# A change to a kernel

A Trainium2 kernel in Tile for eight cores. Each change is traced through the code before it is run; then its result is given, and at the end why.

## The inputs

From the reference program:

~~~python
D_MODEL = 1024
BATCH = 1
SEQ = 2048
DEPTH = 1
D_MIX = D_MODEL
D_POOL = D_MIX // 2
POOL_WINDOWS = (2, 4, 8, 16)
N_POOL_GROUPS = len(POOL_WINDOWS)
POOL_GROUP = D_POOL // N_POOL_GROUPS
D_CONV = D_MIX - D_POOL
CONV_WIDTH = 3
D_PROJ = D_POOL + 3 * D_CONV
N_EXPERTS = 16
N_EXPERT_GROUPS = 4
EXPERTS_PER_GROUP = N_EXPERTS // N_EXPERT_GROUPS
TOP_K = 2
D_EXPERT = D_MODEL // 2
EXPERT_BLOCK = 128
ALPHA = float((2 * DEPTH) ** 0.25)
BETA = float((8 * DEPTH) ** -0.25)
LN_EPS = 1e-5
kernel_name = "hybrid_pool_conv_grouped_moe_deepnorm"
_drawn_inputs = setup_float32
def setup_float32(seed: int = 0) -> dict:
    key = jax.random.key(0)
    ks = jax.random.split(key, 20)
    f32 = jnp.float32
    nrm = lambda k, shape: jax.random.normal(k, shape, f32)
    return {
        "x": nrm(ks[0], (BATCH, SEQ, D_MODEL)),
        "ln_in_g": 1.0 + 0.02 * nrm(ks[1], (D_MODEL,)),
        "ln_in_b": 0.02 * nrm(ks[2], (D_MODEL,)),
        "w_in": nrm(ks[3], (DEPTH, D_MODEL, D_PROJ)) * D_MODEL ** -0.5,
        "pool_w": nrm(ks[4], (DEPTH, N_POOL_GROUPS, POOL_GROUP, POOL_GROUP)) * POOL_GROUP ** -0.5,
        "pool_scale": 1.0 + 0.1 * nrm(ks[5], (DEPTH, D_POOL)),
        "conv_w": nrm(ks[6], (DEPTH, CONV_WIDTH, D_CONV)) * CONV_WIDTH ** -0.5,
        "conv_b": 0.02 * nrm(ks[7], (DEPTH, D_CONV)),
        "w_out": nrm(ks[8], (DEPTH, D_MIX, D_MODEL)) * (D_MIX ** -0.5 * BETA),
        "ln1_g": 1.0 + 0.02 * nrm(ks[9], (DEPTH, D_MODEL)),
        "ln1_b": 0.02 * nrm(ks[10], (DEPTH, D_MODEL)),
        "w_router": nrm(ks[11], (D_MODEL, N_EXPERTS)) * D_MODEL ** -0.5,
        "router_bias": 0.01 * nrm(ks[12], (N_EXPERTS,)),
        "exp_w1": nrm(ks[13], (DEPTH, N_EXPERTS, D_MODEL, D_EXPERT)) * D_MODEL ** -0.5,
        "exp_w3": nrm(ks[14], (DEPTH, N_EXPERTS, D_MODEL, D_EXPERT)) * D_MODEL ** -0.5,
        "exp_w2": nrm(ks[15], (DEPTH, N_EXPERTS, D_EXPERT, D_MODEL)) * (D_EXPERT ** -0.5 * BETA),
        "ln2_g": 1.0 + 0.02 * nrm(ks[16], (DEPTH, D_MODEL)),
        "ln2_b": 0.02 * nrm(ks[17], (DEPTH, D_MODEL)),
    }
def setup_float32(seed=0):
    import zlib
    import numpy as np
    out = dict(_drawn_inputs(seed))
    spreads = {}
    factors = {}
    for name, (base, spread) in spreads.items():
        noise = np.random.default_rng([zlib.crc32(name.encode()), seed]).standard_normal(out[name].shape)
        drawn = base * np.exp(spread * noise) if base else spread * noise
        out[name] = __import__('jax').numpy.asarray(drawn.astype(out[name].dtype))
    for name, factor in factors.items():
        out[name] = (out[name] * factor).astype(out[name].dtype)
    return out
def setup_inputs():
    return {k: jnp.asarray(v).astype(jnp.bfloat16) for k, v in setup_float32(0).items()}
~~~

## The kernel

This version passes the check below.

~~~python
import contextlib
import numpy as np
import concourse.bass as bass
from concourse import mybir
from concourse.replica_groups import get_cc_xor_peer_info
BF = mybir.dt.bfloat16
F32 = mybir.dt.float32
I32 = mybir.dt.int32
ALU = mybir.AluOpType
ACT = mybir.ActivationFunctionType
AX = mybir.AxisListType
G8 = [list(range(8))]
P = 128
D = 1024
T = 256
H = 16
TH = T + H
C = 48
NB = C // 16
SW = 8 * C + 2
NE = 16
ALPHA = float(2 ** 0.25)
EPS = 1e-5
WINS = (2, 4, 8, 16)
RSQRT_MAGIC = 1597463007.0
def input_shard_spec():
    return {}
def core_table():
    tab = np.zeros((8, P, 65), np.float32)
    for c in range(8):
        tab[c, :, 64] = 0.0 if c == 0 else 1.0
        for g, w in enumerate(WINS):
            for i in range(16):
                n = min(i + 1, w) if c == 0 else w
                tab[c, :, g * 16 + i] = 1.0 / n
    return tab
def const_tables():
    ident = np.eye(P, dtype=np.float32)
    su = np.triu(np.ones((P, P), np.float32), 1)
    ones = np.ones((P, P), np.float32)
    iota1 = np.tile(np.arange(1, C + 1, dtype=np.float32), (P, 1))
    tri = np.zeros((4, 4), np.float32)
    for e in range(4):
        for o in range(4):
            tri[e, o] = 1.0 if o < e else 0.0
    tri = np.tile(tri.reshape(1, 16), (P, 1))
    gk = np.tile(np.array([4, 3, 2, 1], np.float32), (P, 1))
    bits = np.array([ALPHA], np.float32).view(np.uint32)
    hi = float((bits & np.uint32(0xFFFF0000)).view(np.float32)[0])
    return np.concatenate([ident, su, ones, iota1, tri, gk, ident * hi, ident * (ALPHA - hi)], axis=1).astype(np.float32)
def kernel(tc, ins, outs):
    nc = tc.nc
    V = nc.vector
    out = outs[0]
    NCON = 5 * P + C + 20
    ctab = nc.inline_tensor(core_table(), name="core_tab")
    ktab = nc.inline_tensor(const_tables(), name="const_tab")
    with contextlib.ExitStack() as st:
        pw = st.enter_context(tc.sbuf_pool(name="wts", bufs=1))
        pc = st.enter_context(tc.sbuf_pool(name="consts", bufs=1))
        pa = st.enter_context(tc.sbuf_pool(name="acts", bufs=1))
        sb3 = st.enter_context(tc.sbuf_pool(name="stage", bufs=3))
        wk = st.enter_context(tc.sbuf_pool(name="work", bufs=2))
        pp = st.enter_context(tc.psum_pool(name="ps", bufs=2))
        x = ins["x"]
        xb = pa.tile([P, 6, D], BF, name="xb", tag="xb")
        xt = xb[:, 0:2]
        xn = xb[:, 2:4]
        xh = xb[:H, 4]
        xnh = xb[:H, 5]
        vec0 = pc.tile([16, P], BF, name="vec0")
        nc.sync.dma_start(out=vec0[0:8, :], in_=ins["ln_in_g"][:].rearrange("(k p) -> k p", p=P))
        nc.sync.dma_start(out=vec0[8:16, :], in_=ins["ln_in_b"][:].rearrange("(k p) -> k p", p=P))
        pid = nc.sync.partition_id()
        con = pc.tile([P, NCON], BF, name="con")
        nc.gpsimd.dma_start(out=con[:], in_=ktab[:, :])
        vecs = pc.tile([36, P], BF, name="vecs")
        row = 0
        for nm, n in (("ln1_g", 8), ("ln1_b", 8), ("pool_scale", 4), ("conv_w", 12), ("conv_b", 4)):
            a = ins[nm]
            if nm == "conv_w":
                src = a[0].rearrange("w (k p) -> (w k) p", p=P)
            else:
                src = a[0].rearrange("(k p) -> k p", p=P)
            nc.gpsimd.dma_start(out=vecs[row:row + n, :], in_=src)
            row += n
        ident = con[:, 0:P]
        su = con[:, P:2 * P]
        ones = con[:, 2 * P:3 * P]
        iota1 = con[:, 3 * P:3 * P + C]
        tri = con[:, 3 * P + C:3 * P + C + 16]
        gk = con[:, 3 * P + C + 16:3 * P + C + 20]
        alpha_hi = con[:, 3 * P + C + 20:4 * P + C + 20]
        alpha_lo = con[:, 4 * P + C + 20:5 * P + C + 20]
        idf = pc.tile([P, P], F32, name="idf")
        nc.sync.dma_start(out=xh, in_=x[0, bass.ds(((pid + 7) % 8) * T + (T - H), H), :])
        nc.sync.dma_start(out=xt[:, 0, :], in_=x[0, bass.ds(pid * T, P), :])
        nc.sync.dma_start(out=xt[:, 1, :], in_=x[0, bass.ds(pid * T + P, P), :])
        tab = pc.tile([P, 65], F32, name="tab")
        nc.sync.dma_start(out=tab[:], in_=ctab[bass.ds(pid, 1), :, :].rearrange("o p f -> p (o f)"))
        win = pw.tile([P, 8, 2048], BF, name="win", tag="big")
        wsrc = ins["w_in"][0].rearrange("(k p) f -> p k f", p=P)
        poolw = pc.tile([P, 4, P], BF, name="poolw")
        for lo in (0, 1536, 1024, 512):
            nc.sync.dma_start(out=win[:, :, lo:lo + 512], in_=wsrc[:, :, lo:lo + 512])
            if lo == 0:
                nc.sync.dma_start(out=poolw[:], in_=ins["pool_w"][0].rearrange("g c d -> c g d"))
        bc = {}
        def load_bc(nm):
            t_ = pc.tile([P, D], BF, name="bc_" + nm, tag="bc", bufs=3)
            a = ins[nm]
            a = a[:] if nm.startswith("ln_in") else a[0]
            nc.sync.dma_start(out=t_[:], in_=a.partition_broadcast(P))
            bc[nm] = t_
        load_bc("ln_in_g")
        load_bc("ln_in_b")
        wout = pw.tile([P, 8, D], BF, name="wout", tag="wout")
        for lo in (0, 512):
            nc.sync.dma_start(out=wout[:, :, lo:lo + 512], in_=ins["w_out"][0].rearrange("(k p) f -> p k f", p=P)[:, :, lo:lo + 512])
        wr = pc.tile([P, 8, NE], BF, name="wr")
        nc.sync.dma_start(out=wr[:], in_=ins["w_router"].rearrange("(k p) e -> p k e", p=P))
        rb = pc.tile([P, NE], BF, name="rb")
        nc.sync.dma_start(out=rb[:], in_=ins["router_bias"][:].partition_broadcast(P))
        w1 = [pw.tile([P, 8, 512], BF, name=f"w1_{j}") for j in range(2)]
        w3 = [pw.tile([P, 8, 512], BF, name=f"w3_{j}") for j in range(2)]
        w2 = [pw.tile([P, 4, D], BF, name=f"w2_{j}") for j in range(2)]
        load_bc("ln1_g")
        for j in range(2):
            if j == 1:
                load_bc("ln1_b")
            e = pid * 2 + j
            nc.sync.dma_start(out=w1[j][:], in_=ins["exp_w1"][0, bass.ds(e, 1)].rearrange("o (k p) f -> p (o k) f", p=P))
            nc.sync.dma_start(out=w3[j][:], in_=ins["exp_w3"][0, bass.ds(e, 1)].rearrange("o (k p) f -> p (o k) f", p=P))
            nc.sync.dma_start(out=w2[j][:], in_=ins["exp_w2"][0, bass.ds(e, 1)].rearrange("o (k p) f -> p (o k) f", p=P))
        load_bc("ln2_g")
        load_bc("ln2_b")
        one1 = pc.tile([1, P], F32, name="one1")
        V.memset(one1[:], 1.0)
        warm = pc.tile([1, 2], F32, name="warm")
        nc.scalar.activation(warm[:, 0:1], one1[:, 0:1], ACT.Exp)
        V.tensor_copy(idf[:], ident)
        R = [pp.tile([P, 512], F32, name=f"R{i}", tag=f"R{i}", bufs=1) for i in range(4)]
        Q = [pp.tile([P, 512], F32, name=f"Q{i}", tag=f"Q{i}", bufs=1) for i in range(2)]
        cnt = {"R": 0, "Q": 0}
        def nextR(ring=4, base=0):
            key = "R%d%d" % (ring, base)
            cnt[key] = cnt.get(key, 0) + 1
            return R[base + (cnt[key] - 1) % ring]
        def nextQ():
            cnt["Q"] += 1
            return Q[(cnt["Q"] - 1) % 2]
        def rsqrt(rs, var):
            v = wk.tile([P, 1], F32, name="rv")
            y = wk.tile([P, 1], F32, name="ry")
            a = wk.tile([P, 1], F32, name="ra")
            V.tensor_scalar(v[:], var, EPS, 256.0, ALU.add, ALU.mult)
            V.tensor_scalar(y[:].bitcast(I32), v[:].bitcast(I32), -0.5, RSQRT_MAGIC, ALU.mult, ALU.add)
            V.scalar_tensor_tensor(a[:], y[:], v[:], y[:], ALU.mult, ALU.mult)
            V.scalar_tensor_tensor(y[:], a[:], -3.0, y[:], ALU.add, ALU.mult)
            V.scalar_tensor_tensor(a[:], y[:], v[:], y[:], ALU.mult, ALU.mult)
            V.scalar_tensor_tensor(rs, a[:], -12.0, y[:], ALU.add, ALU.mult)
        v0T = pc.tile([P, 16], F32, name="v0T")
        vT = pc.tile([P, 36], F32, name="vT")
        hT = pa.tile([P, 8, TH], BF, name="hT")
        hres = [sb3.tile([P, D], F32, name=f"hres{t}", tag="st") for t in range(2)]
        mvi = pc.tile([P, 3, 2], F32, name="mvi")
        rsi = pc.tile([P, 3], F32, name="rsi")
        nmi = pc.tile([P, 3], F32, name="nmi")
        V.memset(mvi[:], 1.0)
        tv0 = pp.tile([P, 16], BF, name="tv0", tag="sm", bufs=2)
        nc.tensor.transpose(tv0[:], vec0[:, :], con[:16, 0:16])
        V.tensor_copy(v0T[:], tv0[:])
        def warm_pe(bank, n):
            for i in range(n):
                nc.tensor.matmul(bank[:, 0:384], ident, con[:, 0:384], start=True, stop=True)
        warm_pe(R[3], 18)
        def stats_in(i):
            if i == 1:
                nc.scalar.activation(xnh, xh, ACT.Identity, scale=-1.0 / (32 * D), accum_out=mvi[:H, 1, 0:1])
                nc.scalar.activation(xnh, xh, ACT.Square, scale=1.0 / 32, bias=mvi[:H, 1, 0:1], accum_out=mvi[:H, 1, 1:2])
            else:
                src = xt[:, i // 2, :]
                s6 = wk.tile([P, 2, 6], F32, name="s6")
                for q in range(2):
                    V.bn_stats(s6[:, q, :], src[:, q * 512:(q + 1) * 512])
                V.bn_aggr(mvi[:, i, :], s6[:])
            rsqrt(rsi[:, i:i + 1], mvi[:, i, 1:2])
            V.scalar_tensor_tensor(nmi[:, i:i + 1], mvi[:, i, 0:1], 32.0 if i == 1 else -1.0, rsi[:, i:i + 1], ALU.mult, ALU.mult)
        def norm_in(i):
            src, dst, p, lo = ((xt[:, 0, :], xn[:, 0, :], P, H), (xh, xnh, H, 0), (xt[:, 1, :], xn[:, 1, :], P, H + P))[i]
            if i != 1:
                V.tensor_scalar(dst[:, 0:512], src[:, 0:512], mvi[:p, i, 0:1], rsi[:p, i:i + 1], ALU.subtract, ALU.mult)
            lo_ = 0 if i == 1 else 512
            nc.scalar.activation(dst[:, lo_:D], src[:, lo_:D], ACT.Identity, scale=rsi[:p, i:i + 1], bias=nmi[:p, i:i + 1])
            tp = pp.tile([P, 8, P], BF, name="tp", tag="sm", bufs=2)
            for k in range(8):
                nc.tensor.transpose(tp[:, k, 0:p], dst[:, k * P:(k + 1) * P], con[:p, 0:p])
            if i == 1:
                th_ = wk.tile([P, 8, H], F32, name="th_", bufs=1)
                V.tensor_tensor(th_[:], tp[:, :, 0:H], v0T[:, 0:8].unsqueeze(2).to_broadcast([P, 8, H]), ALU.mult)
                V.tensor_tensor(th_[:], th_[:], v0T[:, 8:16].unsqueeze(2).to_broadcast([P, 8, H]), ALU.add)
                V.tensor_scalar(hT[:, :, 0:H], th_[:], tab[:, 64:65], None, ALU.mult)
                return
            for k in range(8):
                o_ = hT[:, k, lo:lo + p]
                if k % 2 == 0:
                    V.tensor_scalar(o_, tp[:, k, 0:p], v0T[:, k:k + 1], v0T[:, 8 + k:9 + k], ALU.mult, ALU.add)
                else:
                    nc.scalar.activation(o_, tp[:, k, 0:p], ACT.Identity, scale=v0T[:, k:k + 1], bias=v0T[:, 8 + k:9 + k])
        def residual_in(t):
            i = 2 * t
            nc.gpsimd.tensor_scalar(hres[t][:], xt[:, t, :], mvi[:, i, 0:1], rsi[:, i:i + 1], ALU.subtract, ALU.mult)
            nc.gpsimd.tensor_tensor(hres[t][:], hres[t][:], bc["ln_in_g"][:], ALU.mult)
            nc.gpsimd.tensor_tensor(hres[t][:], hres[t][:], bc["ln_in_b"][:], ALU.add)
        stats_in(1)
        stats_in(0)
        norm_in(0)
        norm_in(1)
        stats_in(2)
        norm_in(2)
        tv = pp.tile([P, 36], BF, name="tv", tag="sm", bufs=2)
        nc.tensor.transpose(tv[:], vecs[:, :], con[:36, 0:36])
        V.tensor_copy(vT[:], tv[:])
        vS = [pa.tile([P, TH], F32, name=f"vS{g}") for g in range(4)]
        zS = [pa.tile([P, TH], F32, name=f"zS{g}") for g in range(4)]
        catT = [pa.tile([P, 8, P], BF, name=f"catT{t}") for t in range(2)]
        def span(t):
            return (0, H + P) if t == 0 else (H + P, TH)
        def proj(ct, lo, hi):
            ps = nextR(2, 0 if lo < P else 2)
            for k in range(8):
                nc.tensor.matmul(ps[:, 0:hi - lo], win[:, k, ct * P:(ct + 1) * P], hT[:, k, lo:hi], start=(k == 0), stop=(k == 7))
            return ps
        pls = {}
        def pool_group(t, g):
            lo, hi = span(t)
            ps = proj(g, lo, hi)
            nc.scalar.copy(vS[g][:, lo:hi], ps[:, 0:hi - lo])
            b0 = t * P
            v = vS[g][:, b0:b0 + H + P]
            cur = v
            W = H + P
            for l in range(g + 1):
                sh = 1 << l
                lo_ = 2 * sh - 1
                nx = wk.tile([P, W], F32, name=f"s{l % 2}")
                V.tensor_tensor(nx[:, lo_:W], cur[:, lo_:W], cur[:, lo_ - sh:W - sh], ALU.add)
                cur = nx
            pl = wk.tile([P, P], BF, name="pl", bufs=7)
            V.scalar_tensor_tensor(pl[:], cur[:, H:W], 1.0 / WINS[g], v[:, H:W], ALU.mult, ALU.subtract)
            if t == 0:
                tm = wk.tile([P, H], F32, name="tm")
                V.tensor_tensor(tm[:], cur[:, H:2 * H], tab[:, g * 16:(g + 1) * 16], ALU.mult)
                V.tensor_tensor(pl[:, 0:H], tm[:], v[:, H:2 * H], ALU.subtract)
            pls[t, g] = pl
        def pool_mix(t, g):
            mx = nextR(2, 2 * t)
            nc.tensor.matmul(mx[:, 0:P], poolw[:, g, :], pls[t, g][:], start=True, stop=True)
            nc.scalar.activation(catT[t][:, g, :], mx[:, 0:P], ACT.Identity, scale=vT[:, 16 + g:17 + g])
        def conv_u(t, j):
            lo, hi = span(t)
            pu = proj(12 + j, lo, hi)
            nc.scalar.copy(zS[j][:, lo:hi], pu[:, 0:hi - lo])
        def conv_z(t, j):
            lo, hi = span(t)
            pz = proj(8 + j, lo, hi)
            V.tensor_tensor(zS[j][:, lo:hi], zS[j][:, lo:hi], pz[:, 0:hi - lo], ALU.mult)
        def conv_out(t, j):
            c0 = H + t * P
            z = zS[j]
            y = wk.tile([P, P], F32, name="y")
            nc.scalar.activation(y[:], z[:, c0:c0 + P], ACT.Identity, scale=vT[:, 28 + j:29 + j], bias=vT[:, 32 + j:33 + j])
            V.scalar_tensor_tensor(y[:], z[:, c0 - 1:c0 + P - 1], vT[:, 24 + j:25 + j], y[:], ALU.mult, ALU.add)
            V.scalar_tensor_tensor(y[:], z[:, c0 - 2:c0 + P - 2], vT[:, 20 + j:21 + j], y[:], ALU.mult, ALU.add)
            pb = proj(4 + j, c0, c0 + P)
            V.tensor_tensor(catT[t][:, 4 + j, :], y[:], pb[:, 0:P], ALU.mult)
        def each(f, t):
            for j in range(4):
                f(t, j)
        g32 = pc.tile([P, 8, NE], F32, name="g32")
        nc.gpsimd.tensor_tensor(g32[:], wr[:], vT[:, 0:8].unsqueeze(2).to_broadcast([P, 8, NE]), ALU.mult)
        b1b = pc.tile([P, 8], BF, name="b1b")
        nc.gpsimd.tensor_copy(b1b[:], vT[:, 8:16])
        bwr = pc.tile([1, NE], F32, name="bwr")
        def router_bias():
            pbw = pp.tile([P, NE], F32, name="pbw", tag="sm", bufs=2)
            for k in range(8):
                nc.tensor.matmul(pbw[0:1, :], b1b[:, k:k + 1], wr[:, k, :], start=(k == 0), stop=(k == 7))
            V.tensor_copy(bwr[:], pbw[0:1, :])
        x1 = [pa.tile([P, D], BF, name=f"x1_{t}") for t in range(2)]
        h1 = x1
        gate = [pa.tile([P, NE], F32, name=f"gate{t}") for t in range(2)]
        PA = [[pa.tile([P, 8, C], BF, name=f"PA{t}{j}") for j in range(2)] for t in range(2)]
        CT = [[pa.tile([P, NB, P], BF, name=f"CT{t}{j}") for j in range(2)] for t in range(2)]
        RX = [[None, None], [None, None]]
        rr = [None, None]
        def ln_tail(halves):
            s6 = wk.tile([P, 2, 6], F32, name="s6")
            for hf in range(2):
                V.bn_stats(s6[:, hf, :], halves[hf])
            mv = wk.tile([P, 2], F32, name="mv")
            V.bn_aggr(mv[:], s6[:])
            rs = wk.tile([P, 1], F32, name="rs")
            rsqrt(rs[:], mv[:, 1:2])
            nm = wk.tile([P, 1], F32, name="nm")
            V.scalar_tensor_tensor(nm[:], mv[:, 0:1], -1.0, rs[:], ALU.mult, ALU.mult)
            return mv, rs, nm
        def out_proj(t):
            pms = []
            for hf in range(2):
                pm = nextQ()
                for k in range(8):
                    nc.tensor.matmul(pm[:], catT[t][:, k, :], wout[:, k, hf * 512:(hf + 1) * 512], start=(k == 0), stop=(k == 7))
                pms.append(pm)
            return pms
        def ln_1(t, pms):
            r = rr[t] = hres[t]
            for hf in range(2):
                sl = slice(hf * 512, (hf + 1) * 512)
                V.scalar_tensor_tensor(r[:, sl], hres[t][:, sl], ALPHA, pms[hf][:], ALU.mult, ALU.add)
            mv, rs, nm = ln_tail([r[:, 0:512], r[:, 512:D]])
            V.tensor_scalar(r[:, 0:512], r[:, 0:512], mv[:, 0:1], rs[:, :], ALU.subtract, ALU.mult)
            nc.scalar.activation(r[:, 512:D], r[:, 512:D], ACT.Identity, scale=rs[:, :], bias=nm[:, :])
            nc.gpsimd.tensor_tensor(h1[t][:], r[:], bc["ln1_g"][:], ALU.mult)
            nc.gpsimd.tensor_tensor(h1[t][:], h1[t][:], bc["ln1_b"][:], ALU.add)
        RS = [None, None]
        SX = {}
        def route_logits(t):
            x1T = wk.tile([P, 8, P], F32, name="x1T", tag="xo", bufs=1)
            for q in range(2):
                tx = pp.tile([P, 4, P], F32, name="tx", tag="sm", bufs=2)
                for k in range(4):
                    nc.tensor.transpose(tx[:, k, :], rr[t][:, (4 * q + k) * P:(4 * q + k + 1) * P], idf[:])
                if q == 0:
                    V.tensor_copy(x1T[:, 0:4], tx[:])
                else:
                    nc.scalar.copy(x1T[:, 4:8], tx[:])
            plg = pp.tile([P, NE], F32, name="plg", tag="sm", bufs=2)
            for k in range(8):
                nc.tensor.matmul(plg[:], x1T[:, k, :], g32[:, k, :], start=(k == 0), stop=False)
            nc.tensor.matmul(plg[:], one1[:, :], bwr[:, :], start=False, stop=True)
            rt = lambda shape, nm, dt=F32: wk.tile(shape, dt, name=nm, bufs=1)
            mx = rt([P, 1], "mx")
            V.tensor_reduce(mx[:], plg[:], AX.X, ALU.max, negate=True)
            ex = rt([P, NE], "ex")
            sm = rt([P, 1], "smx")
            nc.scalar.activation(ex[:], plg[:], ACT.Exp, bias=mx[:], accum_out=sm[:])
            V.reciprocal(sm[:], sm[:])
            pr = rt([P, NE], "pr")
            V.tensor_scalar(pr[:], ex[:], sm[:], None, ALU.mult)
            sel = rt([P, NE], "sel")
            V.tensor_tensor(sel[:], pr[:], rb[:], ALU.add)
            s4 = sel[:].rearrange("p (g e) -> p g e", e=4)
            pairs = rt([P, 4, 6], "pairs")
            V.tensor_tensor(pairs[:, :, 0:3], s4[:, :, 0:3], s4[:, :, 1:4], ALU.add)
            V.tensor_tensor(pairs[:, :, 3:5], s4[:, :, 0:2], s4[:, :, 2:4], ALU.add)
            V.tensor_tensor(pairs[:, :, 5:6], s4[:, :, 0:1], s4[:, :, 3:4], ALU.add)
            gs = rt([P, 4], "gs")
            V.tensor_reduce(gs[:], pairs[:], AX.X, ALU.max)
            oth = s4.unsqueeze(2).to_broadcast([P, 4, 4, 4])
            own = s4.unsqueeze(3).to_broadcast([P, 4, 4, 4])
            cmp = rt([P, 4, 4, 4], "cmp")
            V.tensor_tensor(cmp[:], oth, own, ALU.is_gt)
            ceq = rt([P, 4, 4, 4], "ceq")
            V.tensor_tensor(ceq[:], oth, own, ALU.is_equal)
            gm = rt([P, 1], "gm")
            V.tensor_reduce(gm[:], gs[:], AX.X, ALU.max)
            ceqf = ceq[:].rearrange("p g e o -> p g (e o)")
            V.tensor_tensor(ceqf, ceqf, tri.unsqueeze(1).to_broadcast([P, 4, 16]), ALU.mult)
            V.scalar_tensor_tensor(gs[:], gs[:], gm[:], gk, ALU.is_equal, ALU.mult)
            V.tensor_tensor(cmp[:], cmp[:], ceq[:], ALU.add)
            gm2 = rt([P, 1], "gm2")
            V.tensor_reduce(gm2[:], gs[:], AX.X, ALU.max)
            nb = rt([P, 4, 4], "nb")
            V.tensor_reduce(nb[:], cmp[:], AX.X, ALU.add)
            V.tensor_scalar(gs[:], gs[:], gm2[:], None, ALU.is_equal)
            mg = rt([P, 4, 4], "mg")
            V.tensor_scalar(mg[:], nb[:], 2.0, None, ALU.is_lt)
            M = rt([P, NE], "M", BF)
            V.tensor_tensor(M[:].rearrange("p (g e) -> p g e", e=4), mg[:], gs[:].unsqueeze(2).to_broadcast([P, 4, 4]), ALU.mult)
            RS[t] = pr, M
        def route_rank(t):
            pr, M = RS[t]
            rt = lambda shape, nm, dt=F32: wk.tile(shape, dt, name=nm, bufs=1)
            prk = pp.tile([P, 2, NE], F32, name="prk", tag="sm", bufs=2)
            nc.tensor.matmul(prk[:, 0, :], su, M[:], start=True, stop=True)
            nc.tensor.matmul(prk[:, 1, :], ones, M[:], start=True, stop=True)
            rk = rt([P, NE], "rk", BF)
            V.scalar_tensor_tensor(rk[:], prk[:, 0, :], 1.0, M[:], ALU.add, ALU.mult)
            rkv = rk[:].rearrange("p (r j) -> p r j", j=2)
            cnv = prk[:, 1, :].rearrange("p (r j) -> p r j", j=2)
            for j in range(2):
                V.tensor_tensor(PA[t][j][:], iota1.unsqueeze(1).to_broadcast([P, 8, C]), rkv[:, :, j].unsqueeze(2).to_broadcast([P, 8, C]), ALU.is_equal)
                SX[t, j] = sb3.tile([P, 8, SW], BF, name=f"SX{t}{j}", tag="st")
                nc.scalar.copy(SX[t, j][:, :, 8 * C:SW], cnv)
            pmk = rt([P, NE], "pmk")
            V.tensor_tensor(pmk[:], pr[:], M[:], ALU.mult)
            den = rt([P, 1], "den")
            V.tensor_reduce(den[:], pmk[:], AX.X, ALU.add)
            V.reciprocal(den[:], den[:])
            V.tensor_scalar(gate[t][:], pmk[:], den[:], 0.5, ALU.mult, ALU.mult)
        def dispatch(t, j, ks):
            for k in ks:
                pd = (nextQ() if (t, j) == (1, 1) else nextR())[:, 0:8 * C]
                nc.tensor.matmul(pd, x1[t][:, k * P:(k + 1) * P], PA[t][j][:].rearrange("p r c -> p (r c)"), start=True, stop=True)
                o_ = SX[t, j][:, :, k * C:(k + 1) * C]
                pv = pd.rearrange("p (r c) -> p r c", c=C)
                if k % 8 in (1, 3, 6):
                    V.tensor_copy(o_, pv)
                else:
                    nc.scalar.copy(o_, pv)
        def dispatch_send(t, j):
            if t == 1 and j == 1:
                RX[t][j] = gath[:, 1].rearrange("p r d -> p (r d)")[:, 0:8 * SW].rearrange("p (r f) -> p r f", r=8)
            else:
                RX[t][j] = pa.tile([P, 8, SW], BF, name=f"RX{t}{j}", tag="rx", bufs=3)[:]
            with tc.collective(replica_groups=G8, shared_outs=[RX[t][j]], sems=1) as cc:
                (recv,) = cc.sems
                cc.remote_dma_broadcast_einops(RX[t][j], SX[t, j][:], remote_sem=recv, rearrange="R p S f -> S p R f")
                cc.wait_inc(recv, 16, acquire=[RX[t][j]])
        def combine_weights(t):
            gv = gate[t][:].rearrange("p (r j) -> p r j", j=2)
            for j in range(2):
                PG = wk.tile([P, NB, 8, 16], BF, name="PG")
                V.tensor_tensor(PG[:].rearrange("p b r a -> p r b a"), PA[t][j][:].rearrange("p r (b a) -> p r b a", a=16), gv[:, :, j].unsqueeze(2).unsqueeze(3).to_broadcast([P, 8, NB, 16]), ALU.mult)
                pt = pp.tile([P, NB, P], BF, name="pt", tag="sm", bufs=2)
                for b in range(NB):
                    nc.tensor.transpose(pt[:, b], PG[:, b].rearrange("p r a -> p (r a)"), ident)
                V.tensor_copy(CT[t][j][:], pt[:])
        each(pool_group, 0)
        each(conv_u, 0)
        each(conv_z, 0)
        residual_in(0)
        each(pool_mix, 0)
        each(conv_out, 0)
        pms0 = out_proj(0)
        ln_1(0, pms0)
        each(pool_group, 1)
        each(conv_u, 1)
        each(conv_z, 1)
        residual_in(1)
        router_bias()
        each(pool_mix, 1)
        each(conv_out, 1)
        gath = pw.tile([P, 2, 8, D], BF, name="gath", tag="big")
        RY = [None, None]
        nt = pa.tile([1, 4], I32, name="nt")
        nf = pa.tile([1, 4], F32, name="nf")
        zero = {}
        for t in range(2):
            RY[t] = (pw.tile([P, 2, NB, D], BF, name="RY0", tag="wout") if t == 0 else
                     pa.tile([P, 2, NB, D], BF, name="RY1", tag="xb"))
        def nodep(inst, on):
            tc.add_manual_dep(inst.ins, on.ins.name, mybir.DependencyInfo(mybir.DependencyClass.NoSync, mybir.DependencyReason.DATA), reason="shape register")
        SR = {}
        def expert_sizes(t):
            V.tensor_reduce(nf[:, 2 * t:2 * t + 2], RX[t][0][0:1, :, 8 * C:SW].rearrange("p r c -> p c r"), AX.X, ALU.max)
            V.tensor_scalar(nt[:, 2 * t:2 * t + 2], nf[:, 2 * t:2 * t + 2], 2.0, float(C), ALU.max, ALU.min)
            _, ns = nc.values_load_multi_w_load_instructions(nt[0:1, 2 * t:2 * t + 2], engines=[mybir.EngineType.PE], min_val=2, max_val=C, skip_runtime_bounds_check_because="clamped to 2..C by the instruction above")
            for j in range(2):
                n = ns[j]
                u = 2 * t + j
                sr = [nc.tensor.shape_register(3 * u + i) for i in range(3)]
                SR[u] = sr, nc.tensor.move_shape(sr, [[(1, n), (SW, 8)], [(1, n), (C, 8)], [(1, (n + 31) // 64 * 510 + 2), (1, 1)]])
        hids = {}
        def expert_up(t, j, hts):
            u = 2 * t + j
            X = RX[t][j]
            sr, ms = SR[u]
            if u not in hids:
                hids[u] = wk.tile([P, 4, NB, 8, 16], BF, name="hid")
            hid = hids[u]
            for ht in hts:
                hs = slice(ht * P, (ht + 1) * P)
                p1, p3 = (nextR()[:, 0:8 * C].rearrange("p (r c) -> p r c", c=C) for _ in range(2))
                for pt, w in ((p1, w1), (p3, w3)):
                    for k in range(8):
                        mm = nc.tensor.matmul(pt.shape_from_register(sr[1]), w[j][:, k, hs], X[:, :, k * C:(k + 1) * C].shape_from_register(sr[0]), start=(k == 0), stop=(k == 7))
                        nodep(mm, ms)
                th = wk.tile([P, 8, C], F32, name="th")
                nc.scalar.activation(th[:], p1, ACT.Tanh, scale=0.5)
                V.scalar_tensor_tensor(th[:], th[:], 1.0, p1, ALU.add, ALU.mult)
                V.tensor_tensor(hid[:, ht].rearrange("p b r a -> p r b a"), th[:].rearrange("p r (b a) -> p r b a", a=16), p3.rearrange("p r (b a) -> p r b a", a=16), ALU.mult)
        SY = {}
        def expert_down(t, j, groups):
            u = 2 * t + j
            hid = hids[u]
            sr, ms = SR[u]
            if u not in SY:
                SY[u] = sb3.tile([P, NB, D], BF, name=f"SY{t}{j}", tag="st")
            for g in groups:
                b, hf = g // 2, g % 2
                sl = slice(hf * 512, (hf + 1) * 512)
                py = nextQ()
                for k in range(4):
                    lhsT = hid[:, k, b].rearrange("p r a -> p (r a)")
                    if b == 2:
                        mm = nc.tensor.matmul(py[:].shape_from_register(sr[2]), lhsT, w2[j][:, k, sl].shape_from_register(sr[2]), start=(k == 0), stop=(k == 3))
                        nodep(mm, ms)
                    else:
                        nc.tensor.matmul(py[:], lhsT, w2[j][:, k, sl], start=(k == 0), stop=(k == 3))
                (nc.scalar.copy if hf == 0 else V.tensor_copy)(SY[u][:, b, sl], py[:])
        def expert_send(t, j):
            u = 2 * t + j
            dst = RY[t][:, j]
            with tc.collective(replica_groups=G8, shared_outs=[dst], sems=1) as cc:
                (recv,) = cc.sems
                cc.remote_dma_broadcast_einops(dst, SY[u][:], remote_sem=recv, rearrange="R (S a) b c -> S (R a) b c")
                cc.wait_inc(recv, 16, acquire=[dst])
        pfs = {}
        def combine(t, js):
            for hf in range(2):
                if (t, hf) not in pfs:
                    pfs[t, hf] = nextR()
                pf = pfs[t, hf]
                if 0 in js:
                    for q, al in enumerate((alpha_hi, alpha_lo)):
                        nc.tensor.matmul(pf[:], al, h1[t][:, hf * 512:(hf + 1) * 512], start=(q == 0), stop=False)
                for j in js:
                    for b in range(NB):
                        nc.tensor.matmul(pf[:], CT[t][j][:, b, :], RY[t][:, j, b, hf * 512:(hf + 1) * 512], start=False, stop=(j == 1 and b == NB - 1))
        def send_to_rank0(cc, recv, dst, src, rows):
            for arm in tc.SwitchCoreId([mybir.EngineType.Pool, mybir.EngineType.SP], n=128):
                r = arm.logical % 8
                if r == 0:
                    n = sum(bin(get_cc_xor_peer_info(arm.logical ^ q, q, node_id_4=arm.node_id_4).peer_dma_mask).count("1") for q in range(1, 8))
                    cc.wait_entry_barrier(synchronizes=[dst])
                    cc.wait_inc(recv, n, acquire=[dst])
                    nc.sync.dma_start(out=rows[:, 0], in_=src)
                    nc.sync.dma_start(out=rows[:, 1:8], in_=dst[:, 1:8])
                else:
                    to = get_cc_xor_peer_info(arm.logical, r, node_id_4=arm.node_id_4)
                    cc.remote_dma(dst[:, r], src, remote_sem=recv, pid=to.peer_pid, routing_id=to.peer_routing_id, dma_engine_mask=to.peer_dma_mask)
        def finish_half(t):
            mv, rs, nm = ln_tail([pfs[t, 0][:], pfs[t, 1][:]])
            xo = wk.tile([P, D], BF, name="xo", tag="xo", bufs=1)
            orow = out[0].rearrange("(r t p) f -> t p r f", p=P, t=2)[t]
            with tc.collective(replica_groups=G8, shared_outs=[gath[:, t]], sems=2, stream=f"rank0_{t}") as cc:
                for hf in range(2):
                    sl = slice(hf * 512, (hf + 1) * 512)
                    if hf == 0:
                        V.tensor_scalar(xo[:, sl], pfs[t, 0][:], mv[:, 0:1], rs[:, :], ALU.subtract, ALU.mult)
                    else:
                        nc.scalar.activation(xo[:, sl], pfs[t, 1][:], ACT.Identity, scale=rs[:, :], bias=nm[:, :])
                    V.tensor_tensor(xo[:, sl], xo[:, sl], bc["ln2_g"][:, sl], ALU.mult)
                    V.tensor_tensor(xo[:, sl], xo[:, sl], bc["ln2_b"][:, sl], ALU.add)
                    g_ = gath[:, t, :, sl]
                    send_to_rank0(cc, cc.sems[hf], g_, xo[:, sl], orow[:, :, sl])
        with tc.manual_schedule(engines={mybir.EngineType.PE}):
            route_logits(0)
            pms1 = out_proj(1)
            route_rank(0)
            dispatch(0, 0, range(8))
            dispatch_send(0, 0)
            dispatch(0, 1, range(8))
            dispatch_send(0, 1)
            expert_sizes(0)
            ln_1(1, pms1)
            route_logits(1)
            expert_up(0, 0, range(4))
            route_rank(1)
            for q in range(4):
                dispatch(1, 0, (2 * q, 2 * q + 1))
                expert_down(0, 0, (q,))
            dispatch_send(1, 0)
            expert_down(0, 0, (4, 5))
            expert_send(0, 0)
            for q in range(4):
                expert_up(0, 1, (q,))
                dispatch(1, 1, (2 * q, 2 * q + 1))
            dispatch_send(1, 1)
            combine_weights(0)
            expert_sizes(1)
            expert_down(0, 1, range(6))
            expert_send(0, 1)
            expert_up(1, 0, range(4))
            combine(0, range(2))
            finish_half(0)
            expert_down(1, 0, range(6))
            expert_send(1, 0)
            combine_weights(1)
            expert_up(1, 1, range(4))
            expert_down(1, 1, range(6))
            expert_send(1, 1)
            combine(1, (0,))
            combine(1, (1,))
            finish_half(1)
~~~

## The check

Each version is built for the chip and then run in the instruction-level simulator with its race detector on. The run must end, and the outputs must be finite and agree with the reference within bounds. A version can fail by a data race, a semaphore race, a deadlock, NaN or inf, wrong values, a read of memory that it has not written, or a refusal by the build. The simulator fills memory that was never written with NaN and refuses most reads of bytes that still belong to an earlier tile. Tile gives a tile its slot at its first write; tiles of one tag take their slots in the order in which the code first writes them, while other ready work may be reordered; a deadlock over slots is found when the kernel is built. The race detector takes semaphore waits and drains, with what follows from them, as order. Queue order serves between TensorE's matmuls and transposes, except in the row-tile case below; on another engine it does not order a compute instruction's write after an earlier compute instruction's read, whatever the distance. It also counts as data races, when nothing orders them, two engines on one PSUM bank and 32-partition quadrant, reads included; two matmuls from different row tiles of one tiling mode into one bank and quadrant; and two Pool instructions in which different Q7 cores both read or both write the same 16 partitions, the cores being counted from each operand's start partition. A wait on an engine's compute instruction covers its earlier compute instructions. Most reads of SBUF or PSUM bytes last written under another tensor's name are refused, padding included.

## Change 1, to the kernel above

~~~diff
--- before.py
+++ after.py
@@ -71,6 +71,9 @@
         vec0 = pc.tile([16, P], BF, name="vec0")
         nc.sync.dma_start(out=vec0[0:8, :], in_=ins["ln_in_g"][:].rearrange("(k p) -> k p", p=P))
         nc.sync.dma_start(out=vec0[8:16, :], in_=ins["ln_in_b"][:].rearrange("(k p) -> k p", p=P))
+        lrow = xb[32:33, 4:6]
+        nc.sync.dma_start(out=lrow[:, 0, :], in_=ins["ln_in_g"][:].rearrange("(o d) -> o d", o=1))
+        nc.sync.dma_start(out=lrow[:, 1, :], in_=ins["ln_in_b"][:].rearrange("(o d) -> o d", o=1))
         pid = nc.sync.partition_id()
         con = pc.tile([P, NCON], BF, name="con")
         nc.gpsimd.dma_start(out=con[:], in_=ktab[:, :])
@@ -105,15 +108,13 @@
             nc.sync.dma_start(out=win[:, :, lo:lo + 512], in_=wsrc[:, :, lo:lo + 512])
             if lo == 0:
                 nc.sync.dma_start(out=poolw[:], in_=ins["pool_w"][0].rearrange("g c d -> c g d"))
-        bc = {}
+        bc = {nm: pc.tile([P, D], BF, name="bc_" + nm, tag="bc", bufs=3) for nm in ("ln_in_g", "ln_in_b")}
         def load_bc(nm):
             t_ = pc.tile([P, D], BF, name="bc_" + nm, tag="bc", bufs=3)
             a = ins[nm]
             a = a[:] if nm.startswith("ln_in") else a[0]
             nc.sync.dma_start(out=t_[:], in_=a.partition_broadcast(P))
             bc[nm] = t_
-        load_bc("ln_in_g")
-        load_bc("ln_in_b")
         wout = pw.tile([P, 8, D], BF, name="wout", tag="wout")
         for lo in (0, 512):
             nc.sync.dma_start(out=wout[:, :, lo:lo + 512], in_=ins["w_out"][0].rearrange("(k p) f -> p k f", p=P)[:, :, lo:lo + 512])
@@ -173,7 +174,14 @@
         def warm_pe(bank, n):
             for i in range(n):
                 nc.tensor.matmul(bank[:, 0:384], ident, con[:, 0:384], start=True, stop=True)
-        warm_pe(R[3], 18)
+        warm_pe(R[3], 8)
+        for q, nm in enumerate(("ln_in_g", "ln_in_b")):
+            for hf in range(2):
+                sl = slice(hf * 512, (hf + 1) * 512)
+                pb_ = nextQ()
+                nc.tensor.matmul(pb_[:], con[32:33, 2 * P:3 * P], lrow[:, q, sl], start=True, stop=True)
+                nc.scalar.copy(bc[nm][:, sl], pb_[:])
+        warm_pe(R[3], 6)
         def stats_in(i):
             if i == 1:
                 nc.scalar.activation(xnh, xh, ACT.Identity, scale=-1.0 / (32 * D), accum_out=mvi[:H, 1, 0:1])
@@ -270,8 +278,14 @@
             z = zS[j]
             y = wk.tile([P, P], F32, name="y")
             nc.scalar.activation(y[:], z[:, c0:c0 + P], ACT.Identity, scale=vT[:, 28 + j:29 + j], bias=vT[:, 32 + j:33 + j])
-            V.scalar_tensor_tensor(y[:], z[:, c0 - 1:c0 + P - 1], vT[:, 24 + j:25 + j], y[:], ALU.mult, ALU.add)
-            V.scalar_tensor_tensor(y[:], z[:, c0 - 2:c0 + P - 2], vT[:, 20 + j:21 + j], y[:], ALU.mult, ALU.add)
+            for sh, w in ((1, 24), (2, 20)):
+                zs = z[:, c0 - sh:c0 + P - sh]
+                if t == 0:
+                    V.scalar_tensor_tensor(y[:], zs, vT[:, w + j:w + j + 1], y[:], ALU.mult, ALU.add)
+                else:
+                    yt = wk.tile([P, P], F32, name="yt")
+                    nc.gpsimd.tensor_scalar(yt[:], zs, vT[:, w + j:w + j + 1], None, ALU.mult)
+                    nc.gpsimd.tensor_tensor(y[:], y[:], yt[:], ALU.add)
             pb = proj(4 + j, c0, c0 + P)
             V.tensor_tensor(catT[t][:, 4 + j, :], y[:], pb[:, 0:P], ALU.mult)
         def each(f, t):
@@ -405,7 +419,7 @@
                 nc.tensor.matmul(pd, x1[t][:, k * P:(k + 1) * P], PA[t][j][:].rearrange("p r c -> p (r c)"), start=True, stop=True)
                 o_ = SX[t, j][:, :, k * C:(k + 1) * C]
                 pv = pd.rearrange("p (r c) -> p r c", c=C)
-                if k % 8 in (1, 3, 6):
+                if k % 8 in ((1, 3, 6) if t == 0 else (2, 5)):
                     V.tensor_copy(o_, pv)
                 else:
                     nc.scalar.copy(o_, pv)
@@ -433,15 +447,16 @@
         residual_in(0)
         each(pool_mix, 0)
         each(conv_out, 0)
-        pms0 = out_proj(0)
-        ln_1(0, pms0)
         each(pool_group, 1)
         each(conv_u, 1)
-        each(conv_z, 1)
         residual_in(1)
         router_bias()
-        each(pool_mix, 1)
-        each(conv_out, 1)
+        if True:
+            pms0 = out_proj(0)
+            ln_1(0, pms0)
+            each(conv_z, 1)
+            each(pool_mix, 1)
+            each(conv_out, 1)
         gath = pw.tile([P, 2, 8, D], BF, name="gath", tag="big")
         RY = [None, None]
         nt = pa.tile([1, 4], I32, name="nt")
@@ -552,10 +567,11 @@
             route_rank(0)
             dispatch(0, 0, range(8))
             dispatch_send(0, 0)
+            ln_1(1, pms1)
             dispatch(0, 1, range(8))
             dispatch_send(0, 1)
+        with tc.manual_schedule(engines={mybir.EngineType.PE}):
             expert_sizes(0)
-            ln_1(1, pms1)
             route_logits(1)
             expert_up(0, 0, range(4))
             route_rank(1)
~~~

### Trace

1. Hunks in order.
 - (a) `lrow = xb[32:33, 4:6]` plus two sync DMAs: partition 32 of `xb`, columns 4 and 5, one row of 1024 bf16 each.
 - (b) The `load_bc("ln_in_g")` and `load_bc("ln_in_b")` calls go. Two tiles of tag "bc" (`bufs=3`) are only declared, in a dict comprehension.
 - (c) `warm_pe(R[3], 18)` becomes 8, then four K=1 matmuls into Q0, Q1, Q0, Q1 with four `nc.scalar.copy` into `bc[nm]`, then `warm_pe(R[3], 6)`.
 - (d) `conv_out` with t=1 moves its two taps to GpSimd through a new work tile `yt`.
 - (e) `dispatch` for t=1 alters the Vector/Scalar split of the copies.
 - (f) `out_proj(0)`, `ln_1(0)` and `each(conv_z, 1)` move later.
 - (g) `ln_1(1, pms1)` moves earlier, and the PE manual schedule is split in two.

2. Hunk (a). `xh = xb[:H, 4]` and `xnh = xb[:H, 5]` cover partitions 0 to 15; `lrow` covers partition 32, so the bytes are disjoint. The source `rearrange("(o d) -> o d", o=1)` is [1, 1024] and matches `lrow[:, 0, :]`. `xb` now takes its slot at this DMA, and RY1 follows it in tag "xb" much later. Closed.

3. Hunk (c), operands. `con[32:33, 2 * P:3 * P]` is the ones block, with K=1 and M=128; `lrow[:, q, sl]` is K=1, N=512, also starting at partition 32. The output is 512 fp32, exactly one 2 KiB bank, which the Trainium skill gives as the limit for one matmul. The product 1.0 × g is a bf16 value in fp32, so the copy back to bf16 is exact. Legal.

4. Could the K=1 row tile at partition 32 meet another row tile in the same bank? Q0 and Q1 hold only these four matmuls until `out_proj(0)`, whose K is 128, the full array. The third matmul reuses Q0 after the Scalar copy of the first, a dependency Tile tracks through that bank. Nothing from a different row tile of the same mode lands in Q0 or Q1.

5. Hunk (b), slots of tag "bc". Who writes first, in code order? The declarations `bc = {nm: pc.tile(...)}` write nothing. The writes in code order are:
 - `load_bc("ln1_g")`, before the expert loop: first write 1.
 - `load_bc("ln1_b")`, at j == 1: first write 2.
 - `load_bc("ln2_g")`, after the loop: first write 3.
 - `load_bc("ln2_b")`: first write 4.
 - `nc.scalar.copy(bc[nm][:, sl], pb_[:])` with nm = "ln_in_g", after `warm_pe(R[3], 8)`: first write 5.
 - The same with "ln_in_b": first write 6.

 Before the change the order was ln_in_g, ln_in_b, ln1_g, ln1_b, ln2_g, ln2_b, where the fourth to sixth waited for the two ln_in tiles and for ln1_g.

6. Run the three slots. ln1_g takes slot 0, ln1_b slot 1, ln2_g slot 2. ln2_b needs a released slot. The accessors of each holder are:
 - ln1_g is read by `nc.gpsimd.tensor_tensor(h1[t][:], r[:], bc["ln1_g"][:], ALU.mult)` in `ln_1(0)` and `ln_1(1)`.
 - ln1_b is read on the next line of the same function.
 - ln2_g is read by `finish_half(0)` and `finish_half(1)`.

 So the earliest release is that of ln1_g, after `ln_1(1)`.

7. Can `ln_1(1)` run before ln2_b has its slot? `ln_1(t)` does `r = rr[t] = hres[t]` and reads `hres[t][:, sl]`. `hres[t]` is produced by `residual_in(t)`, which executes `nc.gpsimd.tensor_tensor(hres[t][:], hres[t][:], bc["ln_in_g"][:], ALU.mult)` and then adds `bc["ln_in_b"]`. These read the tiles of first writes 5 and 6. Tiles of one tag are first written in code order, so write 5 comes after write 4, the ln2_b load.

 The cycle is: the ln2_b load waits for ln1_g's release; that waits for `ln_1(1)`; that waits for `residual_in`; that waits for the copy into `bc["ln_in_g"]`; that waits its turn behind ln2_b.

8. Would the cycle open if the copy could pass the blocked ln2_b load? Slots 0, 1 and 2 would still belong to ln1_g, ln1_b and ln2_g, and `bc["ln_in_g"]` would need one of them. Every release stands behind `ln_1` or `finish_half`, and `finish_half` itself follows `ln_1` through `h1` and `combine`. So ln_in_g gets no slot in that order either. First writes ahead of the loads would break it, which the code order rules out.

9. Does the dict hide a rebind, so that `residual_in` reads another tile? `load_bc` stores `bc[nm] = t_` only for ln1 and ln2 names; the ln_in entries remain the declared tiles. `residual_in(0)` does read the tiles filled by the Scalar copies, and the dependency stands.

10. Hunk (d). `yt`, `zs`, `vT` and `y` are all SBUF, so GpSimd's lack of a PSUM port is not touched. All four operands start at partition 0 and span 128 partitions, so each Q7 core stays on its own 16. `y` passes from Scalar to Pool to Vector with dependencies Tile sees. The slice `w + j:w + j + 1` reproduces columns 24+j and 20+j.

11. Hunk (e) only swaps the engine of the PSUM read between two that may read PSUM.

12. Hunk (f). `out_proj(0)` reads `catT[0]`, complete after `each(conv_out, 0)`. `pl` has 7 buffers: the eighth tile, (1,3), reuses that of (0,0), whose reader `pool_mix(0, 0)` precedes it. `conv_z(1, j)` still follows `conv_u(1, j)` and precedes `conv_out(1, j)`. No cycle of its own.

13. Hunk (g). `ln_1(1)` has no TensorE work; it needs `pms1` from `out_proj(1)`, issued before it, and `hres[1]`. In tag "st" the order remains hres0, hres1, SX00, SX01, and SX01 waits for hres0, last read in `route_logits(0)`. The later matmuls keep their textual order in the second block.

14. Weighing. The slot cycle of tag "bc" is certain, since it follows from code order, `bufs=3` and the data path through `residual_in`, whatever other work is reordered. It is met while Tile assigns slots at build, before any simulated access could race or return bad values. The other hunks show no fault. The forecast is a deadlock over the "bc" slots, reported when the kernel is built.

Verdict before the run: it deadlocks (chance of passing: 3 in 100).

### Result

The version deadlocked.

~~~text
concourse.bass_interp.DeadlockException: Deadlock detected!
Tile bc_ln2_b_168 (needed by I-169, InstDMACopy from kernel.py::116) is waiting for a slot of tag 'bc' of pool 'consts' (bufs=3); all of that tag's slots are held by bc_ln1_b_161, bc_ln1_g_156, bc_ln2_g_166.
If the tiles on a line above must be live at the same time, raise bufs= for their tag or give some of them another tag.
Core 0, ins I-202, InstTensorCopy from kernel.py::183 deadlocked waiting for instruction I-169, InstDMACopy from kernel.py::116 to start in instruction I-202
Core 0, ins I-204, InstTensorCopy from kernel.py::183 deadlocked waiting for instruction I-169, InstDMACopy from kernel.py::116 to start in instruction I-204
Core 0, ins I-205, InstMatmult from kernel.py::182 deadlocked waiting for instruction I-202, InstTensorCopy from kernel.py::183 to complete in instruction I-205
Core 0, ins I-206, InstTensorCopy from kernel.py::183 deadlocked waiting for instruction I-205, InstMatmult from kernel.py::182 to complete in instruction I-206
Core 0, ins I-206, InstTensorCopy from kernel.py::183 deadlocked waiting for instruction I-202, InstTensorCopy from kernel.py::183 to start in instruction I-206
Core 0, ins I-207, InstMatmult from kernel.py::182 deadlocked waiting for instruction I-204, InstTensorCopy from kernel.py::183 to complete in instruction I-207
Core 0, ins I-208, InstTensorCopy from kernel.py::183 deadlocked waiting for instruction I-207, InstMatmult from kernel.py::182 to complete in instruction I-208
Core 0, ins I-208, InstTensorCopy from kernel.py::183 deadlocked waiting for instruction I-202, InstTensorCopy from kernel.py::183 to start in instruction I-208
Core 0, ins I-486, InstTensorTensor from kernel.py::221 deadlocked waiting for instruction I-202, InstTensorCopy from kernel.py::183 to complete in instruction I-486
Core 0, ins I-486, InstTensorTensor from kernel.py::221 deadlocked waiting for instruction I-204, Inst
~~~

## Trying a fix

Steps 5 to 7 found this: bc_ln2_b_168 (I-169) waits for one of three "bc" slots held by ln1_b, ln1_g and ln2_g, and copies I-202 and I-204 wait behind it. The four loads must follow the ln_in copies; that needs no extra SBUF, unlike a new tag.

~~~diff
--- before.py
+++ after.py
@@ -126,14 +126,9 @@
         w3 = [pw.tile([P, 8, 512], BF, name=f"w3_{j}") for j in range(2)]
         w2 = [pw.tile([P, 4, D], BF, name=f"w2_{j}") for j in range(2)]
-        load_bc("ln1_g")
         for j in range(2):
-            if j == 1:
-                load_bc("ln1_b")
             e = pid * 2 + j
             nc.sync.dma_start(out=w1[j][:], in_=ins["exp_w1"][0, bass.ds(e, 1)].rearrange("o (k p) f -> p (o k) f", p=P))
             nc.sync.dma_start(out=w3[j][:], in_=ins["exp_w3"][0, bass.ds(e, 1)].rearrange("o (k p) f -> p (o k) f", p=P))
             nc.sync.dma_start(out=w2[j][:], in_=ins["exp_w2"][0, bass.ds(e, 1)].rearrange("o (k p) f -> p (o k) f", p=P))
-        load_bc("ln2_g")
-        load_bc("ln2_b")
         one1 = pc.tile([1, P], F32, name="one1")
         V.memset(one1[:], 1.0)
@@ -183,4 +178,6 @@
                 nc.scalar.copy(bc[nm][:, sl], pb_[:])
         warm_pe(R[3], 6)
+        for nm in ("ln1_g", "ln1_b", "ln2_g", "ln2_b"):
+            load_bc(nm)
         def stats_in(i):
             if i == 1:
~~~

The order becomes ln_in_g, ln_in_b, ln1_g, ln1_b, ln2_g, ln2_b. ln1_b and ln2_g then wait only for `residual_in(1)`, ahead of `ln_1(0)` in the code, and ln2_b for `ln_1(1)`, ahead of `finish_half(0)`. No tile is added. The remaining risk is a second fault that the deadlock hid, in the K=1 matmuls, the Pool taps, the split schedule, or the SBUF total with `yt`. Chance of passing: 86 in 100.

The patched version passed the check.

The pass confirms that first writes in the order ln_in before ln1 and ln2 cure the fault; the patched version was not run on a chip. All hunks ran together, so none is proven alone. "The four loads must follow the ln_in copies" is too strong: by the slot count, `load_bc("ln1_g")` could have stayed, with three holders before `ln1_b`. Given up is the place of the ln1 loads before and between the expert weights.

## Why change 1 failed

The rule that decides the case is given by the check: a tile takes its slot at its first write, not at `pc.tile(...)`, and tiles of one tag are first written in code order. With `bufs=3`, the fourth writer needs a release that depends neither on that write itself nor on a later first write of its tag. Before the change, `load_bc("ln_in_g")` and `load_bc("ln_in_b")` came first, so the fourth load waited only for `residual_in`.

On a chip. The build stops while the instructions are being ordered, so no program exists and nothing reaches a chip.

The trace in hindsight. The forecast was right, and steps 5 to 7 decided it. Step 9 properly excluded a rebind of the ln_in tiles. The build stopped before any run of the failing version, so steps 2 to 4 and 10 to 13 were not tested by a run there. The patched version keeps the operands of step 3 and the hunks that those steps cleared, and it passed the check with all of them together. No second fault showed.

To carry over. When a change moves the first write of a tile, for example from a load to a later computed write, list the first writes of every tile of that tag in code order again, and check that each one beyond `bufs` waits on a release that needs neither that tile nor one further down the list.
